# A change to a kernel

A Trainium2 kernel in Tile. Each change is traced through the code before it is run; then its result is given, and at the end why.

## The inputs

From the reference program:

~~~python
D_MODEL = 1024
BATCH = 1
SEQ = 512
DEPTH = 2
CHUNK = 64
HEAD_DIM = 64
N_HEADS_ATTN = 8
N_IDX_HEADS = 4
IDX_DIM = 64
TOPK_MAX = 256
Q_BLOCK = 64
N_HEADS_RET = 4
N_HEADS_MLSTM = 4
CONV_WIDTH = 4
ROPE_THETA = 10000.0
N_EXPERTS = 16
N_GROUPS = 4
EXPERTS_PER_GROUP = N_EXPERTS // N_GROUPS
TOP_K_EXPERTS = 2
D_FF_EXPERT = 256
LN_EPS = 1e-5
MIX_ATTN = N_HEADS_ATTN * HEAD_DIM
MIX_RET = N_HEADS_RET * HEAD_DIM
MIX_MLSTM = N_HEADS_MLSTM * HEAD_DIM
D_MIX = MIX_ATTN + MIX_RET + MIX_MLSTM
DEEPNORM_ALPHA = (2.0 * DEPTH) ** 0.25
DEEPNORM_BETA = (8.0 * DEPTH) ** -0.25
SPLIT_SIZES = (
    MIX_ATTN, MIX_ATTN, MIX_ATTN,
    N_IDX_HEADS * IDX_DIM, IDX_DIM, N_IDX_HEADS,
    MIX_RET, MIX_RET, MIX_RET, MIX_RET,
    MIX_MLSTM, MIX_MLSTM, MIX_MLSTM, MIX_MLSTM,
    N_HEADS_MLSTM, N_HEADS_MLSTM,
)
IN_PROJ_WIDTH = sum(SPLIT_SIZES)
SPLIT_OFFSETS = tuple(int(v) for v in np.cumsum((0,) + SPLIT_SIZES)[:-1])
SPLIT_POINTS = SPLIT_OFFSETS[1:]
B_CONV = 4
def setup_inputs(seed=0):
    out = dict(first_inputs(seed))
    for name, value in second_inputs(seed + 1).items():
        if name != "x":
            out[name + "_2"] = value
    return out
def setup_inputs(seed=0):
    import zlib
    import numpy as np
    out = dict(_drawn_inputs(seed))
    spreads = {}
    factors = {'i_bias': 48.627,
     'conv_b': 4.725,
     'rwkv_w1_2': 5.692,
     'rwkv_w2_2': 5.326,
     'rwkv_k_k_2': 3.105,
     'rwkv_ln_g_2': 3.053,
     'rwkv_ln_b_2': 6.87,
     'attn_q_g_2': 8.0,
     'attn_k_g_2': 8.0}
    for name, (base, spread) in spreads.items():
        noise = np.random.default_rng([zlib.crc32(name.encode()), seed]).standard_normal(out[name].shape)
        drawn = base * np.exp(spread * noise) if base else spread * noise
        out[name] = jnp.asarray(drawn.astype(out[name].dtype))
    for name, factor in factors.items():
        out[name] = (out[name] * factor).astype(out[name].dtype)
    return out
~~~

## The kernel

This version passes the check below. Parts that the changes do not touch are left out, as marked.

~~~python
import numpy as np
from contextlib import ExitStack, contextmanager
import concourse.bass as bass
import concourse.bacc as bacc
import concourse.tile as tile
from concourse import mybir
from concourse.bass_utils import run_bass_kernel_spmd
F32 = mybir.dt.float32
F32R = mybir.dt.float32r
I32 = mybir.dt.int32
U32 = mybir.dt.uint32
AF = mybir.ActivationFunctionType
OP = mybir.AluOpType
AX = mybir.AxisListType
PSUM = bass.MemoryType.PSUM
D = 1024
S = 512
# ... lines 18 to 22 left out
MXP = dict(g=2, s=4, t=2)
MXW = (22, 0)
WRAW = 3
MOEW = (3, 4)
BLK = 96
ODP = dict(g=3, s=3, t=2)
ODL = dict(lanes=2, every=2, room=2)
MXL = dict(lanes=3, every=1, room=1)
MIX_ORDER = (("r", 0), ("r", 1), ("a", 0), ("a", 1), ("m", 0), ("a", 2), ("m", 1), ("a", 3))
def wtiles(w, c=128):
    k, n = w.shape
# ... lines 34 to 36 left out
def constants():
# ... lines 38 to 40 left out
    c["ropesign"] = np.where(np.arange(128) // 32 % 2 == 0, f(-1.0), f(1.0))[:, None].astype(f)
# ... lines 42 to 48 left out
    tab = np.where((x - ki)[None] >= 0, tab, 0.0)
# ... lines 50 to 54 left out
    c["causneg"] = np.where(s[:, None] > s[None, :], f(NEG), f(0.0)).astype(f)
# ... lines 56 to 64 left out
    c["neginc"] = np.where(row <= t64, f(0.0), f(NEG)).astype(f)
# ... lines 66 to 80 left out
def layout(i):
# ... lines 82 to 85 left out
    a["pos"] = np.ascontiguousarray(i["positions"])
# ... lines 87 to 147 left out
    a["w_moe"] = wm
# ... lines 149 to 153 left out
class Net:
    def __init__(self, tc, I, ctx):
        self.tc, self.nc, self.I = tc, tc.nc, I
        self.ctx = ctx
        self.const = ctx.enter_context(tc.tile_pool(name="const", bufs=1))
        self.small = ctx.enter_context(tc.tile_pool(name="small", bufs=2))
        self.lnp = ctx.enter_context(tc.tile_pool(name="lnp", bufs=1))
        self.wp = ctx.enter_context(tc.tile_pool(name="wp", bufs=1))
# ... lines 162 to 175 left out
        dram = ctx.enter_context(tc.tile_pool(name="dram", bufs=1, space=bass.MemoryType.DRAM))
        self.hbuf = [dram.tile([S, D], F32, name=f"hbuf{l}") for l in range(2)]
        self.obuf = [dram.tile([128, S], F32, name=f"obuf{k}") for k in range(8)]
        self.xbuf = [dram.tile([D, S], F32, name=f"xbuf{n}") for n in range(3)]
        self.xres = dram.tile([D, S], F32, name="xres")
        self.gbuf = dram.tile([2, 4, S], F32, name="gbuf")
        self.ybuf = [dram.tile([2 * S, D], F32, name=f"ybuf{l}") for l in range(2)]
    def uid(self):
        self.n = getattr(self, "n", 0) + 1
        return self.n
    def tmp(self, bufs=8):
        return self.small.tile([128, S], F32, name="tmp", tag="tmp", bufs=bufs)
    def load(self, name, shape, ap=None, pool=None, eng=None):
        t = (pool or self.const).tile(shape, F32, name=f"c_{name}_{self.uid()}")
        (eng or self.nc.gpsimd).dma_start(t, self.I[name] if ap is None else ap)
        return t
    @contextmanager
    def psum(self, **banks):
        if getattr(self, "ps", None) is not None:
            self.ps_ctx.__exit__(None, None, None)
        old = getattr(self, "banks", None)
        def begin(b):
            self.banks = b
            self.ps_ctx = self.tc.tile_pool(name="ps", bufs=1, space=PSUM)
            self.ps = self.ps_ctx.__enter__()
        begin(banks)
        yield
        self.ps_ctx.__exit__(None, None, None)
        self.ps = None
        if old is not None:
            begin(old)
    def pt(self, tag):
        return self.ps.tile([128, 512], F32, name="ps_" + tag, tag="ps_" + tag, bufs=self.banks[tag])
    def weights(self, ap, n=1024, nk=8, pool=None, bufs=(WRAW, 3)):
        nc = self.nc
        raw = (pool or self.wp).tile([128, nk, n // nk], F32, name="wraw", tag="wraw", bufs=bufs[0])
        nc.sync.dma_start(raw, ap)
        return self.halves(raw, pool, bufs)
    def halves(self, raw, pool=None, bufs=(WRAW, 3)):
        nc = self.nc
        hi = (pool or self.wp).tile(list(raw.shape), F32R, name="whi", tag="whi", bufs=bufs[1])
        nc.scalar.activation(hi, raw, AF.Copy)
        lo = (pool or self.wp).tile(list(raw.shape), F32R, name="wlo", tag="wlo", bufs=bufs[1])
        nc.vector.tensor_tensor(lo, raw, hi.bitcast(F32), op=OP.subtract)
        return hi, lo
    def split(self, pool, src, name, shape):
        hi = pool.tile(shape, F32R, name=name + "hi")
        lo = pool.tile(shape, F32R, name=name + "lo")
        self.nc.scalar.activation(hi, src, AF.Copy)
        self.nc.vector.tensor_tensor(lo, src, hi.bitcast(F32), op=OP.subtract)
        return hi, lo
    def mm3(self, p, w, x, nk=8):
        nc = self.nc
        whi, wlo = w
        xhi, xlo = x
        for k in range(nk):
            for n, (a, b) in enumerate(((whi, xhi), (whi, xlo), (wlo, xhi))):
                nc.tensor.matmul(p, a[:, k, :], b[:, k, :], start=(k == 0 and n == 0), stop=(k == nk - 1 and n == 2))
    def gemm(self, wap, x, nk=8, n=1024):
        w = self.weights(wap, n, nk)
        p = self.pt("g")
        self.mm3(p, w, x, nk)
        return p
    def rope_tables(self):
        nc, I = self.nc, self.I
        with self.tc.tile_pool(name="rope", bufs=1) as tp:
            pos = tp.tile([128, S], I32, name="pos")
            nc.gpsimd.dma_start(pos, I["pos"].to_broadcast([128, S]))
            inv = self.load("invfreq", [128, 1], pool=tp)
            posf = tp.tile([128, S], F32, name="posf")
            nc.vector.tensor_copy(posf, pos)
# ... lines 247 to 251 left out
            nc.vector.tensor_scalar(n, n, MAGIC, None, op0=OP.subtract)
# ... lines 253 to 259 left out
            self.sin = self.first.tile([128, S], F32, name="sin")
            self.cos = self.first.tile([128, S], F32, name="cos")
# ... lines 262 to 268 left out
    def ada_begin(self):
        nc, I = self.nc, self.I
        self.cact = self.first.tile([128, D], F32, name="cact")
        nc.sync.dma_start(self.cact, I["c"].to_broadcast([128, D]))
        nc.scalar.activation(self.cact, self.cact, AF.Silu)
        self.mods = [self.first.tile([128, 48], F32, name=f"mod{l}") for l in range(2)]
        bias = [self.load("b_ada", [128, 48], I["b_ada"][l], pool=self.first) for l in range(2)]
# ... lines 276 to 279 left out
    def ada(self, pool, l, m, eng, bufs):
        raw = pool.tile([128, D], F32, name="adaw", tag="adaw", bufs=bufs)
        eng.dma_start(raw, self.I["w_ada"][l, m])
        self.nc.vector.tensor_tensor_reduce(raw, raw, self.cact, 1.0, self.bias[l][:, m:m + 1], op0=OP.mult, op1=OP.add,
                                            accum_out=self.mods[l][:, m:m + 1])
    def affine_split(self, pool, X, scale, shift, tag="h"):
        nc = self.nc
        hi = pool.tile([128, 8, S], F32R, name=tag + "hi", tag="acthi")
        lo = pool.tile([128, 8, S], F32R, name=tag + "lo", tag="actlo")
        for k in range(8):
            t = self.tmp()
            nc.vector.tensor_scalar(t, X[:, k, :], scale[:, k:k + 1], shift[:, k:k + 1], op0=OP.mult, op1=OP.add)
            nc.scalar.activation(hi[:, k, :], t, AF.Copy)
            nc.vector.tensor_tensor(lo[:, k, :], t, hi[:, k, :].bitcast(F32), op=OP.subtract)
        return hi, lo
# ... lines 295 to 307 left out
    def attend(self, t, q, k, v, bias, scale, out):
# ... lines 309 to 313 left out
        nm = self.small.tile([128, 2], F32, name="nm", bufs=4)
# ... lines 315 to 326 left out
    def attention(self, u, bias, scale):
# ... lines 328 to 331 left out
        on = self.w2().rearrange("p (t d) -> p t d", t=4)
        for hh in range(2):
            b = slice(64 * hh, 64 * hh + 64)
# ... lines 335 to 343 left out
    def weave(self, feeder, cores, lanes, every, room, side=iter(())):
        live, tick = [None] * lanes, 0
# ... lines 346 to 356 left out
        for _ in side:
            pass
    def mixers(self, l, h, res, gain, columns=(), debug=None):
        nc, I, tc = self.nc, self.I, self.tc
        small = self.small
        W = lambda j: self.gemm(I["w_in"][l, j], h)
        with ExitStack() as st:
# ... lines 364 to 377 left out
            r4 = slice(64, 68)
# ... lines 379 to 382 left out
            def index(u):
                for t in (3, 2, 1):
# ... lines 385 to 396 left out
                    for r in range(16):
                        m8 = small.tile([128, 8], F32, name="m8")
# ... lines 399 to 404 left out
            def gates(mix):
# ... lines 406 to 410 left out
                nc.vector.scalar_tensor_tensor(lf[r4], mix[r4], 0.0, t1[r4], op0=OP.min, op1=OP.subtract)
# ... lines 412 to 414 left out
                nc.vector.tensor_tensor(mix[r4], t1[r4], B[r4], op=OP.subtract)
# ... lines 416 to 430 left out
            def att_prep(u):
                m = u["m"]
                for n in ("k", "q"):
                    t = self.w2()
                    self.rope(W({"k": 3, "q": 7}[n] + m), t)
# ... lines 436 to 438 left out
                natural(W(11 + m), v)
# ... lines 440 to 445 left out
            def ret_prep(u):
                m = u["m"]
                for n, j in (("k", 17), ("q", 15)):
                    t = self.w2()
                    self.rope(W(j + m), t)
# ... lines 451 to 453 left out
                natural(W(19 + m), v)
                u["v"] = v
                yield
                p = W(21 + m)
# ... lines 458 to 463 left out
            def ret_core(u):
                q, k, v = u["q"], u["k"], u["v"]
                yr = self.w2().rearrange("p (i d) -> p i d", i=4)
                for hh in range(2):
                    b = slice(64 * hh, 64 * hh + 64)
# ... lines 469 to 492 left out
            def ml_prep(u):
                m = u["m"]
                for n, j in (("q", m), ("k", 2 + m)):
                    o = self.w2()
                    self.conv_silu(W(23 + j), cw, j, o, cb)
# ... lines 498 to 501 left out
                p = W(27 + m)
# ... lines 503 to 510 left out
                nc.scalar.activation(t1, W(29 + m), AF.Tanh, scale=0.5)
# ... lines 512 to 518 left out
            def ml_core(u):
                q, k, mv, mo = u["q"], u["k"], u["v"], u["o"]
                yn = A.tile([128, 4, 2, 65], F32, name="yn", tag="yn", bufs=1)
                for h2 in range(2):
                    hh = 2 * u["m"] + h2
                    b = slice(64 * h2, 64 * h2 + 64)
# ... lines 525 to 527 left out
                    for j in range(4):
                        dm = small.tile([128, 128], F32, name="dm")
# ... lines 530 to 551 left out
                den = small.tile([128, 4, 2], F32, name="den")
# ... lines 553 to 570 left out
            def feed():
                u = {"iq": [self.w2() for _ in range(2)], "ik": self.w2()}
                mix = self.w2()
                p = W(2)
# ... lines 575 to 577 left out
                for m in range(2):
                    self.rope(W(m), u["iq"][m])
# ... lines 580 to 595 left out
    def out_partial(self, w, units, nk, res, gain, debug=None):
        nc = self.nc
        while not all("done" in u for u in units if u["out"] < nk):
            yield
        self.o = self.pair("ohi", "olo")
        for k in range(nk):
# ... lines 602 to 604 left out
        for m in range(8):
# ... lines 606 to 609 left out
            p = self.gemm(w[m, :, 0:nk], tuple(x[:, 0:nk] for x in self.o), nk, 128 * nk)
# ... lines 611 to 616 left out
    def out_rest(self, units, nk, debug=None):
        for k in range(nk, 8):
            self.split_out(self.o, k, debug)
    def out_last(self, w, nk):
        n = 8 - nk
        per = 8 // n
        for m in range(8):
            if m % per == 0:
                ww = self.weights(w[m:m + per, :, nk:].rearrange("m p k c -> p m (k c)"), 1024, per)
            p = self.pt("g")
            self.mm3(p, tuple(x[:, m % per].rearrange("p (k c) -> p k c", k=n) for x in ww), tuple(x[:, nk:] for x in self.o), n)
            yield p
    def split_out(self, o, k, debug=None):
# ... lines 630 to 635 left out
        nc.vector.tensor_tensor(o[1][:, k, :], t, o[0][:, k, :].bitcast(F32), op=OP.subtract)
# ... lines 637 to 651 left out
    def open_group(self, p):
        n = p.shape[-1]
# ... lines 654 to 669 left out
    def center(self, X, m, st):
        self.nc.vector.tensor_tensor(X[:, m, :], X[:, m, :], st["mean"], op=OP.subtract)
        self.sumsq(st, X[:, m, :], m, True)
    def rstd(self, st, eps):
        v = self.small.tile([128, 4], F32, name="ln_v")
# ... lines 675 to 684 left out
    def fold(self, gain, bias, scale, shift, name):
        nc = self.nc
        a = self.small.tile([128, 8], F32, name=name + "_a")
        b = self.small.tile([128, 8], F32, name=name + "_b")
        nc.vector.tensor_tensor(a, gain, scale, op=OP.mult)
        nc.vector.tensor_tensor(b, bias, scale, op=OP.mult)
        nc.vector.tensor_tensor(b, b, shift, op=OP.add)
        return a, b
    def moe_consts(self):
        nc = self.nc
        F = self.first
# ... lines 696 to 698 left out
        self.before = self.load("before", [128, 128], pool=F)
        self.tokid = self.load("tokid", [128, 4, 16], pool=F)
        self.order = self.load("order", [128, 16], pool=F)
    def router(self, fa, fb):
        nc = self.nc
        w = self.lnp.tile([128, 8, 16], F32, name="wrf", tag="wrf")
        nc.vector.tensor_tensor(w, self.wr, fa[:, :, None].to_broadcast([128, 8, 16]), op=OP.mult)
        p = self.pt("t")
        nc.tensor.matmul(p[:, 0:128], self.mean, w.rearrange("p k e -> p (k e)"), start=True, stop=True)
        for m in range(8):
            nc.tensor.matmul(p[:, 128:144], fb[:, m:m + 1].to_broadcast([128, 128]), self.wr[:, m, :], start=(m == 0), stop=(m == 7))
        mu = self.small.tile([128, 16], F32, name="wmean")
        nc.vector.tensor_reduce(mu, p[:, 0:128].rearrange("p (k e) -> p e k", k=8), axis=AX.X, op=OP.add)
        nc.vector.tensor_tensor(w, w, mu[:, None, :].to_broadcast([128, 8, 16]), op=OP.subtract)
        cb = self.small.tile([128, 16], F32, name="cb")
        nc.vector.tensor_copy(cb, p[:, 128:144])
        diag = [self.tmp() for _ in range(2)]
        for m in range(8):
            nc.vector.tensor_scalar(diag[m // 4][:, (m % 4) * 128:(m % 4) * 128 + 128], self.ident, fa[:, m:m + 1], None, op0=OP.mult)
        fbr = [self.tmp() for _ in range(2)]
        for q in range(2):
            nc.scalar.activation(fbr[q], self.spread(fb[:, 4 * q:4 * q + 4]), AF.Copy)
        return w, cb, diag, fbr
    def logits(self, st, X, m, w):
        if m == 0:
            st["logits"] = self.pt("t")[0:16, :]
        self.nc.tensor.matmul(st["logits"], w[:, m, :], X[:, m, :], start=(m == 0), stop=(m == 7))
    def moe(self, l, X, st, diag, fbr, cb, lng, lnb, mod, st2, ctxpool):
        nc, I, tc, small = self.nc, self.I, self.tc, self.small
        act = ctxpool
        hbuf = self.hbuf[l]
        ybuf = self.ybuf[l]
# ... lines 731 to 736 stand in the diff
            for i in range(4):
                nc.tensor.transpose(pl[:, 16 * i:16 * i + 16], lT[:, i * 128:(i + 1) * 128], self.ident[0:16, 0:16])
            hn = act.tile([128, 4, 1024], F32, name="hn", tag="actlo")
            for m in range(8):
                self.center(X, m, st)
                p = self.pt("t")
                for i in range(4):
                    nc.tensor.matmul(p[:, i * 128:(i + 1) * 128], X[:, m, i * 128:(i + 1) * 128],
# ... lines 745 to 755 stand in the diff
            nc.vector.tensor_tensor(sc, sc, cb[:, None, :].to_broadcast([128, 4, 16]), op=OP.add)
            nc.scalar.activation(sc, sc, AF.Sigmoid)
            bi = T("bi")
            nc.vector.tensor_tensor(bi, sc, self.br[:, None, :].to_broadcast([128, 4, 16]), op=OP.add)
            b2 = bi.rearrange("p i (x two) -> p (i x) two", two=2)
            A, B = T("A", (128, 32)), T("B", (128, 32))
            nc.vector.tensor_tensor(A, b2[:, :, 0], b2[:, :, 1], op=OP.max)
            nc.vector.tensor_tensor(B, b2[:, :, 0], b2[:, :, 1], op=OP.min)
            A2 = A.rearrange("p (x two) -> p x two", two=2)
            B2 = B.rearrange("p (x two) -> p x two", two=2)
            m1, m2, u = T("m1", (128, 16)), T("m2", (128, 16)), T("u", (128, 16))
            nc.vector.tensor_tensor(m1, A2[:, :, 0], A2[:, :, 1], op=OP.max)
            nc.vector.tensor_tensor(m2, A2[:, :, 0], A2[:, :, 1], op=OP.min)
            nc.vector.tensor_tensor(u, B2[:, :, 0], B2[:, :, 1], op=OP.max)
            nc.vector.tensor_tensor(m2, m2, u, op=OP.max)
            nc.vector.tensor_tensor(m1, m1, m2, op=OP.add)
            def first_max(v, n, name):
                mx = T(name + "m", (128, 4))
                oh = T(name, (128, 4, n))
                od = self.order[:, None, :n].to_broadcast([128, 4, n])
                nc.vector.tensor_reduce(mx, v, axis=AX.X, op=OP.max)
                nc.vector.tensor_tensor(oh, v, mx[:, :, None].to_broadcast([128, 4, n]), op=OP.is_equal)
                nc.vector.tensor_tensor(oh, oh, od, op=OP.mult)
                nc.vector.tensor_reduce(mx, oh, axis=AX.X, op=OP.max)
                nc.vector.tensor_tensor(oh, od, mx[:, :, None].to_broadcast([128, 4, n]), op=OP.is_equal)
                return oh
            og = first_max(m1.rearrange("p (i g) -> p i g", i=4), 4, "og")
# ... lines 783 to 788 left out
            o1 = first_max(bm, 16, "o1")
            nc.vector.scalar_tensor_tensor(bm, o1, -2.0e30, bm, op0=OP.mult, op1=OP.add)
            o2 = first_max(bm, 16, "o2")
            sel = T("sel")
            nc.vector.tensor_tensor(sel, o1, o2, op=OP.add)
            info = T("info", (128, 4, 16, 3))
            w = T("w")
            nc.vector.tensor_tensor(w, sc, sel, op=OP.mult)
            ws = T("ws", (128, 4))
            nc.vector.tensor_reduce(ws, w, axis=AX.X, op=OP.add)
            nc.vector.reciprocal(ws, ws)
            nc.vector.tensor_tensor(info[:, :, :, 2], w, ws[:, :, None].to_broadcast([128, 4, 16]), op=OP.mult)
            nc.vector.tensor_copy(info[:, :, :, 0], self.tokid)
            nc.vector.scalar_tensor_tensor(info[:, :, :, 1], o2, float(S), self.tokid, op0=OP.mult, op1=OP.add)
            pb = self.pt("s")
            self_flat = sel.rearrange("p i e -> p (i e)")
            nc.tensor.matmul(pb[:, 0:64], self.before, self_flat, start=True, stop=True)
            nc.tensor.matmul(pb[:, 64:128], self.ones[:, 0:128], self_flat, start=True, stop=True)
            pos = T("pos")
            tot = T("tot")
            nc.vector.tensor_copy(pos, pb[:, 0:64].rearrange("p (i e) -> p i e", i=4))
            nc.vector.tensor_copy(tot, pb[:, 64:128].rearrange("p (i e) -> p i e", i=4))
            for i in range(1, 4):
                nc.vector.tensor_tensor(pos[:, i, :], pos[:, i, :], tot[:, i - 1, :], op=OP.add)
                nc.vector.tensor_tensor(tot[:, i, :], tot[:, i, :], tot[:, i - 1, :], op=OP.add)
            nc.vector.scalar_tensor_tensor(pos, pos, 1.0, sel, op0=OP.add, op1=OP.mult)
            nc.vector.tensor_scalar(pos, pos, -1.0, None, op0=OP.add)
            most = T("most", (128, 1))
# ... lines 817 to 822 stand in the diff
            def collect(pos_e, info_e, x, shift):
                pi = self.pt("s")
                for i in range(4):
# ... lines 826 to 834 stand in the diff
                                             bounds_check=S - 1, oob_is_err=False)
                return {"ids": ids, "gw": gw, "x": x}
            def turn(u):
                x = u["x"]
                xhi = P.tile([128, 8, BLK], F32R, name="xhi", tag="xhi", bufs=2)
                xlo = P.tile([128, 8, BLK], F32R, name="xlo", tag="xlo", bufs=2)
                for q in range(2):
                    p = self.pt("t")
                    for k in range(4):
                        nc.tensor.transpose(p[:, k * BLK:(k + 1) * BLK], x[:, (4 * q + k) * 128:(4 * q + k + 1) * 128],
                                            self.ident[0:BLK, 0:BLK])
                    c = slice(4 * q, 4 * q + 4)
                    pr = p[:, 0:4 * BLK].rearrange("p (k t) -> p k t", k=4)
                    nc.scalar.activation(xhi[:, c, :], pr, AF.Copy)
                    nc.vector.tensor_tensor(xlo[:, c, :], pr, xhi[:, c, :].bitcast(F32), op=OP.subtract)
                u["xT"] = xhi, xlo
            def up(u, wunit):
                xhi, xlo = u["xT"]
                pg = self.pt("g")[0:BLK]
                for half in range(2):
                    c = slice(256 * half, 256 * half + 256)
                    for q in range(2):
                        whi, wlo = wunit(2 * half + q)
                        for k in range(4):
                            for n, (a, b) in enumerate(((xhi, whi), (xlo, whi), (xhi, wlo))):
                                nc.tensor.matmul(pg[:, c], a[:, 4 * q + k, :], b[:, k * 256:(k + 1) * 256],
                                                 start=(q == 0 and k == 0 and n == 0), stop=(q == 1 and k == 3 and n == 2))
                gs = P.tile([BLK, 256], F32, name="gs", tag="gs", bufs=2)
                nc.scalar.activation(gs, pg[:, 0:256], AF.Silu)
                nc.vector.scalar_tensor_tensor(gs, pg[:, 256:512], u["gw"], gs, op0=OP.mult, op1=OP.mult)
                u["gs"] = gs
            def flip(u):
                gs = u["gs"]
                p = self.pt("t")
                for k in range(2):
                    nc.tensor.transpose(p[:, k * BLK:(k + 1) * BLK], gs[:, k * 128:(k + 1) * 128], self.ident[0:BLK, 0:BLK])
                ghi = P.tile([128, 2 * BLK], F32R, name="ghi", tag="ghi", bufs=2)
                glo = P.tile([128, 2 * BLK], F32R, name="glo", tag="glo", bufs=2)
                nc.scalar.activation(ghi, p[:, 0:2 * BLK], AF.Copy)
                nc.vector.tensor_tensor(glo, p[:, 0:2 * BLK], ghi.bitcast(F32), op=OP.subtract)
                u["g"] = ghi, glo
            def down(u, wunit):
                ghi, glo = u["g"]
                py = [self.pt("g")[0:BLK], self.pt("g")[0:BLK]]
                for k in range(2):
                    whi, wlo = wunit(4 + k)
                    c = slice(BLK * k, BLK * k + BLK)
                    for n, (a, b) in enumerate(((ghi, whi), (glo, whi), (ghi, wlo))):
                        for z in range(2):
                            nc.tensor.matmul(py[z], a[:, c], b[:, 512 * z:512 * z + 512],
                                             start=(k == 0 and n == 0), stop=(k == 1 and n == 2))
                y = P.tile([BLK, 1024], F32, name="y", tag="y", bufs=2)
                nc.scalar.activation(y[:, 0:512], py[0], AF.Copy)
# ... lines 888 to 893 stand in the diff
                    pe = P.tile([128, 4], F32, name="pe")
                    nc.vector.tensor_copy(pe, pos[:, :, bass.ds(e, 1)].rearrange("p i e -> p (i e)"))
                    ie = P.tile([128, 4, 3], F32, name="ie")
# ... lines 897 to 918 stand in the diff
                    down(U[e - 1], W(e - 1))
                if e == 0:
                    fx = [small.tile([128, 8], F32, name=f"fx{n}") for n in range(2)]
                    nc.vector.tensor_scalar(fx[0], lng, ALPHA, None, op0=OP.mult)
                    nc.vector.tensor_scalar(fx[1], lnb, ALPHA, None, op0=OP.mult)
                    rb = self.spread(v, "s")
                    for m in range(8):
                        nc.vector.scalar_tensor_tensor(X[:, m, :], X[:, m, :], fx[0][:, m:m + 1], rb, op0=OP.mult, op1=OP.mult)
                        nc.scalar.activation(X[:, m, :], X[:, m, :], AF.Identity, bias=fx[1][:, m:m + 1])
            flip(U[15])
            down(U[15], W(15))
        with tc.tile_pool(name="comb", bufs=1) as P:
            for q in range(4):
                t = P.tile([128, 2, 4, 256], F32, name=f"yn{q}")
                for n in range(2):
                    nc.sync.dma_start(t[:, n], ybuf.rearrange("(c i p) n -> c p i n", p=128, c=2)[n, :, :, 256 * q:256 * q + 256])
                nc.vector.tensor_tensor(t[:, 0], t[:, 0], t[:, 1], op=OP.add)
                for m in (2 * q, 2 * q + 1):
                    p = self.pt("t")
                    c = slice(128 * (m % 2), 128 * (m % 2) + 128)
                    self.transposes(p, lambda i: t[:, 0, i, c])
                    self.residual(X, m, p, mod[:, 40:48], X[:, m, :], st2, True)
    def weights1(self, ap, pool=None, bufs=(WRAW, 3)):
        hi, lo = self.weights(ap, pool=pool, bufs=bufs)
        return hi.rearrange("p k n -> p (k n)"), lo.rearrange("p k n -> p (k n)")
    def rms_split(self, X, g, st, tag="n"):
        nc = self.nc
        rb = self.spread(self.rstd(st, 1e-6))
        hi, lo = self.pair(tag + "hi", tag + "lo")
        for k in range(8):
            t = self.tmp()
            nc.vector.scalar_tensor_tensor(t, X[:, k, :], g[:, k:k + 1], rb, op0=OP.mult, op1=OP.mult)
            nc.scalar.activation(hi[:, k, :], t, AF.Copy)
            nc.vector.tensor_tensor(lo[:, k, :], t, hi[:, k, :].bitcast(F32), op=OP.subtract)
        return hi, lo
    def split_rows(self, t, k, hl):
        nc = self.nc
        nc.scalar.activation(hl[0][:, k, :], t, AF.Copy)
# ... lines 957 to 973 stand in the diff
        tl = lambda: self.w2().rearrange("p (c t) -> p c t", c=8)
        eye = self.masks[:, 8, :]
        def each(out, a, b):
            for x in range(8):
                for r in (slice(0, 64), slice(64, 128)):
                    nc.tensor.matmul(out[r, x, :], a[r, x, :], eye[r] if b is None else b[r, x, :], start=True, stop=True)
        def bank():
            return self.pt("s").rearrange("p (c t) -> p c t", c=8)
        Sv = tl()
        nc.vector.tensor_tensor(Sv, NT, bc(self.masks[:, 0, :]), op=OP.mult)
        nc.vector.tensor_tensor(Sv, Sv, bc(eye), op=OP.add)
        p = bank()
        each(p, Sv, None)
        Tv = tl()
        nc.scalar.activation(Tv, p, AF.Copy)
        yield
        for n in range(1, 6):
            off = tl()
            nc.vector.tensor_tensor(off, NT, bc(self.masks[:, n, :]), op=OP.mult)
            p = bank()
            each(p, off, Tv)
            Y = off
            nc.vector.tensor_tensor(Y, p, bc(eye), op=OP.add)
            yield
            if n < 5:
                p2 = bank()
                each(p2, Sv, Y)
# ... lines 1001 to 1030 left out
        nc, I, tc = self.nc, self.I, self.tc
# ... lines 1032 to 1061 left out
    def lora(self):
        nc, I, h = self.nc, self.I, self.h
        mu = self.rw["mu"]
        for n in range(2):
            raw = self.wp.tile([128, 8, 128], F32, name="wraw", tag="wraw", bufs=WRAW)
            nc.sync.dma_start(raw, I["lora_w"][n])
            wb = self.wp.tile([128, 8, 128], F32, name="wraw", tag="wraw", bufs=WRAW)
            for q, c in ((0, slice(0, 64)), (1, slice(64, 128))) if n == 0 else ((2, slice(0, 128)),):
                nc.vector.tensor_tensor(wb[:, :, c], raw[:, :, c], mu[:, q, :, None].to_broadcast([128, 8, c.stop - c.start]),
                                        op=OP.mult)
            nc.vector.tensor_tensor(raw, raw, wb, op=OP.subtract)
            pb = self.pt("g")
            self.mm3(pb, self.halves(wb), h)
# ... lines 1075 to 1078 left out
            self.mm3(pa, self.halves(raw), h)
# ... lines 1080 to 1097 left out
    def rwkv_prep(self, u):
# ... lines 1099 to 1103 left out
        c = slice(128 * m, 128 * m + 128)
        AT = self.w4().rearrange("p (z t) -> p z t", z=2)
        mixed = []
        for n in range(3):
# ... lines 1108 to 1112 left out
            nc.vector.tensor_tensor(o, xs[:, 0:S], xs[:, 1:], op=OP.subtract)
# ... lines 1114 to 1150 left out
        nc.vector.tensor_tensor(e, cs, sg, op=OP.subtract)
# ... lines 1152 to 1156 left out
        eL = self.small.tile([128, 8], F32, name="rw_eL", bufs=4)
# ... lines 1158 to 1165 left out
    def rwkv_core(self, u):
# ... lines 1167 to 1170 left out
        c = slice(128 * m, 128 * m + 128)
        halves = (slice(0, 64), slice(64, 128))
        v3 = lambda x: x.rearrange("p (c t) -> p c t", c=8)
        N = lambda: self.w2().rearrange("p (j h t) -> p j h t", j=4, h=2)
        flat = lambda x: x.rearrange("p j h t -> p (j h) t")
        def scores(x, ma, mr):
            for hh in range(2):
                pv = self.pt("s").rearrange("p (j z t) -> p j z t", j=4, z=2)
                for ch in range(8):
                    cc = slice(64 * ch, 64 * ch + 64)
                    nc.tensor.matmul(pv[halves[ch % 2], ch // 2], x[halves[hh], cc], AT[halves[hh], :, cc], start=True, stop=True)
# ... lines 1182 to 1189 left out
        def each(out, pairs, c2s=(0, 1)):
            for j in range(4):
                for hh in range(2):
                    for c2 in c2s:
                        q = halves[c2]
# ... lines 1195 to 1201 left out
        iv = self.invert(flat(NT), inv)
# ... lines 1203 to 1225 left out
        each(lambda j, hh, c2: p[halves[c2], j, hh], [(ka, vn)])
# ... lines 1227 to 1233 left out
        for q in range(2):
            p = self.pt("s").rearrange("p (j h z) -> p j h z", j=2, h=2)
            for j in range(2):
                for hh in range(2):
                    for c2 in range(2):
                        rr = halves[c2]
# ... lines 1240 to 1244 left out
        He, GT, QT = flat(kn), flat(bn), flat(NT)
        pc = [self.pt("s").rearrange("p (z j d) -> p z j d", z=2, j=4) for _ in range(2)]
        for c2 in range(2):
            each(lambda j, hh, c2: pc[c2][halves[hh], 0, j], [(bn, U0), (kn, vn)], (c2,))
            each(lambda j, hh, c2: pc[c2][halves[hh], 1, j], [(Wn, bn)], (c2,))
# ... lines 1250 to 1255 left out
        def chain(ch):
            pz = self.pt("s")
            for hh in range(2):
                rr = halves[hh]
# ... lines 1260 to 1263 left out
        for c2 in range(2):
            p = self.pt("s")[:, :256].rearrange("p (j d) -> p j d", j=4)
            each(lambda j, hh, c2: p[halves[hh], j], [(Wn, br)], (c2,))
# ... lines 1267 to 1270 left out
        each(lambda j, hh, c2: p[halves[c2], j, hh], [(kr, vn), (br, U0)])
        y = flat(ka)
        nc.scalar.activation(y, flat(p), AF.Copy)
# ... lines 1274 to 1282 left out
        for hh in range(2):
            pz = self.pt("s")[:, :256].rearrange("p (j d) -> p j d", j=4)
            for ch in range(8):
                if ch:
                    nc.tensor.matmul(pz[halves[ch % 2], ch // 2], QT[halves[hh], ch, :], Z[halves[hh], ch, :],
# ... lines 1288 to 1302 left out
    def head_norm2(self, y, eps, factor=1.0):
        nc = self.nc
        s = self.small.tile([128, 8], F32, name="hn_s")
        nc.vector.tensor_reduce(s, y, axis=AX.X, op=OP.add)
        nc.vector.tensor_scalar(s, s, 1.0 / 64, None, op0=OP.mult)
        nc.vector.tensor_tensor(y, y, s[:, :, None].to_broadcast([128, 8, 64]), op=OP.subtract)
        sq = self.tmp().rearrange("p (g d) -> p g d", g=8)
        nc.scalar.activation(sq, y, AF.Square)
        v = self.small.tile([128, 8], F32, name="hn_v")
# ... lines 1312 to 1316 left out
        nc, I, d = self.nc, self.I, self.gd
# ... lines 1318 to 1327 left out
    def gdn_consts(self, A):
        nc, I, d = self.nc, self.I, self.gd
# ... lines 1330 to 1332 left out
        rb, ra = slice(0, 4), slice(32, 36)
# ... lines 1334 to 1374 left out
    def gdn_prep(self, u):
        nc, d, pr = self.nc, self.gd, u["m"]
        v3 = lambda z: z.rearrange("p (c t) -> p c t", c=8)
        KQ = [self.w4().rearrange("p (c z t) -> p c z t", c=8, z=2) for _ in range(2)]
# ... lines 1379 to 1412 left out
    def gdn_core(self, u):
        nc, d, pr = self.nc, self.gd, u["m"]
        rb, ra = slice(0, 4), slice(32, 36)
        G, gl, psel, ng = d["G"], d["gl"], d["psel"], d["ng"]
        KQ, VP = u["KQ"], u["VP"]
        halves = (slice(0, 64), slice(64, 128))
# ... lines 1419 to 1425 left out
        sc = self.small.tile([128, 4, 8], F32, name="gd_sc")
# ... lines 1427 to 1431 left out
        nc.vector.tensor_tensor(E, v3(pg), nat[:, 1, :, None].to_broadcast([128, 8, 64]), op=OP.subtract)
# ... lines 1433 to 1438 left out
        for q in range(2):
            c4 = slice(4 * q, 4 * q + 4)
            p = self.pt("s")
            pv = p.rearrange("p (c z t) -> p c z t", c=4, z=2)
            for cc in range(4):
                for hh in range(2):
                    nc.tensor.matmul(pv[halves[hh], cc], KQ[hh][:, 4 * q + cc, 0, :], KQ[hh][:, 4 * q + cc], start=True, stop=True)
# ... lines 1446 to 1455 left out
        for q in range(2):
            c4 = slice(4 * q, 4 * q + 4)
            p = self.pt("s")
            pv = p.rearrange("p (c t) -> p c t", c=4)
            for cc in range(4):
                for hh in range(2):
                    nc.tensor.matmul(pv[halves[hh], cc, :], KQ[hh][:, 4 * q + cc, 0, :], self.ident, start=True, stop=True)
# ... lines 1463 to 1478 left out
        for ch in range(8):
            if ch:
                pk = self.pt("s")
                for hh in range(2):
                    nc.tensor.matmul(pk[halves[hh], 0:128], KQ[hh][:, ch, 0, :], St[:, hh, :], start=True, stop=True)
                rhs = quarter()
                nc.vector.scalar_tensor_tensor(rhs, pk[:, 0:128], nb[:, ch:ch + 1], vb[:, ch, :], op0=OP.mult, op1=OP.add)
                for hh in range(2):
                    nc.tensor.matmul(pk[halves[hh], 128:256], KQ[hh][:, ch, 1, :], St[:, hh, :], start=True, stop=True)
# ... lines 1488 to 1493 left out
            for r in halves:
# ... lines 1495 to 1498 left out
            if ch < 7:
                pz = [self.pt("s") for _ in range(2)]
                for hh in range(2):
                    r = halves[hh]
# ... lines 1503 to 1512 left out
            for r in halves:
# ... lines 1514 to 1519 left out
        v = self.small.tile([128, 8], F32, name="gd_v")
# ... lines 1521 to 1542 left out
    def odd(self, h, debug=None):
        nc, I, tc, small = self.nc, self.I, self.tc, self.small
        W = lambda j: self.gemm(I["attn_w"][j], h)
        with ExitStack() as st:
# ... lines 1547 to 1557 left out
            def prep(u):
                m = u["m"]
                rns = []
                for n in range(2):
                    p = W(3 * m + n)
# ... lines 1563 to 1577 left out
                nc.scalar.activation(t1, W(3 * m + 2), AF.Copy)
# ... lines 1579 to 1597 left out
    def ffn(self, i, X, h, st):
        nc, I, tc = self.nc, self.I, self.tc
        with tc.tile_pool(name="ffn", bufs=1) as P:
            v = self.rstd(st, 1e-6)
            nc.vector.tensor_tensor(v, v, v, op=OP.mult)
            r2 = P.tile([128, S], F32, name="r2")
            nc.scalar.activation(r2, self.spread(v), AF.Copy)
            for half in range(2):
                fhi = P.tile([128, 16, S], F32R, name="fhi", tag="fhi")
                flo = P.tile([128, 16, S], F32R, name="flo", tag="flo")
                for j in range(16):
# ... lines 1609 to 1613 left out
                    nc.vector.tensor_tensor(flo[:, j, :], t, fhi[:, j, :].bitcast(F32), op=OP.subtract)
                for m in range(8):
                    p = self.pt("g")
                    for q in range(2):
                        whi, wlo = self.weights(I["mlp_w2"][i, 2 * half + q, m])
# ... lines 1619 to 1625 left out
    def ple(self, i, X, act, st, gains):
        nc, I, tc = self.nc, self.I, self.tc
        with tc.tile_pool(name="ple", bufs=1) as P:
            pT = self.load("pT", [128, 2, S], I["pT"][i], pool=P)
            ps = self.split(P, pT, "pT", [128, 2, S])
            pp = P.tile([128, 8, S], F32, name="pp")
            s2 = {}
            for q in range(2):
                w = self.weights(I["ple_p"][i, :, 4 * q:4 * q + 4].rearrange("p m k c -> p (m k) c"))
                for m in range(4):
                    p = self.pt("g")
                    self.mm3(p, (w[0][:, 2 * m:2 * m + 2], w[1][:, 2 * m:2 * m + 2]), ps, nk=2)
# ... lines 1638 to 1642 left out
            hi = act.tile([128, 8, S], F32R, name="xhi2", tag="acthi")
            lo = act.tile([128, 8, S], F32R, name="xlo2", tag="actlo")
            for k in range(8):
                nc.scalar.activation(hi[:, k, :], X[:, k, :], AF.Copy)
                nc.vector.tensor_tensor(lo[:, k, :], X[:, k, :], hi[:, k, :].bitcast(F32), op=OP.subtract)
            for m in range(8):
                p = self.gemm(I["ple_w"][i, m], (hi, lo))
# ... lines 1650 to 1655 left out
    def forward(self, out):
        tc, I = self.tc, self.I
        self.act = self.ctx.enter_context(tc.tile_pool(name="act", bufs=1))
        self.ng = {(n, l): self.load(f"norm_g", [128, 8], I["norm_g"][l, n], pool=self.lnp) for n in range(3) for l in range(2)}
        with tc.tile_pool(name="first", bufs=1) as self.first:
            h = self.first_block()
        self.second_block(h, out)
    def pair(self, hi, lo):
        return (self.act.tile([128, 8, S], F32R, name=hi, tag="acthi"), self.act.tile([128, 8, S], F32R, name=lo, tag="actlo"))
    def rows(self, t):
        return t.rearrange("(k p) n -> p k n", p=128)
    def first_block(self):
        nc, I, tc, act, vw = self.nc, self.I, self.tc, self.act, self.rows
# ... lines 1669 to 1671 left out
        with tc.tile_pool(name="ada", bufs=1) as PA:
# ... lines 1673 to 1676 left out
        ln = {(n, l): self.load(f"{n}", [128, 8], I[n][l], pool=self.first)
              for n in ("ln_mix_g", "ln_mix_b", "ln_ffn_g", "ln_ffn_b") for l in range(2)}
        with tc.tile_pool(name="X", bufs=1) as PX:
# ... lines 1680 to 1682 left out
        fx = [self.first.tile([128, 8], F32, name=f"fx{n}") for n in range(2)]
# ... lines 1684 to 1688 left out
        for l in range(2):
            mod = mods[l]
            self.mixers(l, h, back[l], mod[:, 16:24], [(l, m) for m in range(16, 48)] + [(1, m) for m in range(16) if l == 0])
            with tc.tile_pool(name="X", bufs=1) as PX:
# ... lines 1693 to 1696 left out
                wr, cb, diag, fbr = self.router(fa, fb)
# ... lines 1698 to 1703 left out
                self.moe(l, X, st, diag, fbr, cb, g, b, mod, st2, act)
# ... lines 1705 to 1726 left out
    def second_block(self, h, out):
        nc, I, tc, act, vw, ng = self.nc, self.I, self.tc, self.act, self.rows, self.ng
        for i in range(2):
            (self.even if i == 0 else self.odd)(h)
            with tc.tile_pool(name="X", bufs=1) as PX:
# ... lines 1732 to 1754 left out
def kernel(**inputs):
    arrays = layout({k: np.asarray(v) for k, v in inputs.items()})
    nc = bacc.Bacc("TRN2", target_bir_lowering=False, num_devices=1)
    I = {k: nc.dram_tensor(k, v.shape, mybir.dt.from_np(v.dtype), kind="ExternalInput").ap() for k, v in arrays.items()}
# ... lines 1759 to 1763 left out
~~~

## The check

Each version is built for the chip and then run in the instruction-level simulator with its race detector on. The run must end, and the outputs must be finite and agree with the reference within bounds. A version can fail by a data race, a semaphore race, a deadlock, NaN or inf, wrong values, a read of memory that it has not written, or a refusal by the build. The simulator fills memory that was never written with NaN and refuses most reads of bytes that still belong to an earlier tile. Tile gives a tile its slot at its first write; tiles of one tag take their slots in the order in which the code first writes them, while other ready work may be reordered; a deadlock over slots is found when the kernel is built.

## Change 1, to the kernel above

~~~diff
--- before.py
+++ after.py
@@ -731,6 +731,8 @@
         with ExitStack() as es:
             P = es.enter_context(tc.tile_pool(name="moe", bufs=1))
             T = lambda n, shape=(128, 4, 16), dt=F32: P.tile(list(shape), dt, name=n)
+            W = lambda e: (lambda u: self.weights1(I["w_moe"][l, e, u], P if u < 4 else None, MOEW if u < 4 else (WRAW, 3)))
+            early = [W(0)(u) for u in range(4)]
             lT = self.tmp()[0:16]
             nc.scalar.activation(lT, st["logits"], AF.Copy)
             pl = self.pt("g")[:, 0:64]
@@ -745,11 +747,6 @@
                                      diag[m // 4][:, (m % 4) * 128:(m % 4) * 128 + 128], start=True, stop=True)
                 nc.scalar.activation(hn[:, :, m * 128:(m + 1) * 128], p.rearrange("p (i c) -> p i c", i=4), AF.Copy)
             v = self.rstd(st, 1e-5)
-            for i in range(4):
-                for q in range(2):
-                    c = slice(512 * q, 512 * q + 512)
-                    nc.vector.scalar_tensor_tensor(hn[:, i, c], hn[:, i, c], v[:, i:i + 1], fbr[q], op0=OP.mult, op1=OP.add)
-                nc.sync.dma_start(hbuf[128 * i:128 * i + 128], hn[:, i, :])
             sc = T("sc")
             nc.vector.tensor_tensor(sc, pl.rearrange("p (i e) -> p i e", i=4), v[:, :, None].to_broadcast([128, 4, 16]),
                                     op=OP.mult)
@@ -817,6 +814,11 @@
             nc.vector.tensor_reduce(most, tot[:, 3, :], axis=AX.X, op=OP.max)
             flag = T("flag", (128, 1), I32)
             nc.vector.tensor_copy(flag, most)
+            for i in range(4):
+                for q in range(2):
+                    c = slice(512 * q, 512 * q + 512)
+                    nc.vector.scalar_tensor_tensor(hn[:, i, c], hn[:, i, c], v[:, i:i + 1], fbr[q], op0=OP.mult, op1=OP.add)
+                nc.sync.dma_start(hbuf[128 * i:128 * i + 128], hn[:, i, :])
             xg = [P.tile([BLK, 1024], F32, name=f"xg{n}") for n in range(3)]
             for t in xg:
                 nc.gpsimd.memset(t, 0.0)
@@ -826,9 +828,9 @@
                     oh = P.tile([128, BLK], F32, name="oh", tag="oh", bufs=4)
                     nc.vector.tensor_scalar(oh, self.iota[:, 0:BLK], float(shift), pos_e[:, i:i + 1], op0=OP.add, op1=OP.is_equal)
                     nc.tensor.matmul(pi[0:BLK, 0:3], oh, info_e[:, i, :], start=(i == 0), stop=(i == 3))
-                ids = P.tile([BLK, 2], U32, name="ids", tag="ids", bufs=4)
+                ids = P.tile([BLK, 2], U32, name="ids", tag="ids", bufs=5)
                 nc.vector.tensor_scalar(ids, pi[0:BLK, 0:2], float(FAR), None, op0=OP.add)
-                gw = P.tile([BLK, 1], F32, name="gw", tag="gw", bufs=4)
+                gw = P.tile([BLK, 1], F32, name="gw", tag="gw", bufs=5)
                 nc.vector.tensor_copy(gw, pi[0:BLK, 2:3])
                 nc.gpsimd.indirect_dma_start(out=x, out_offset=None, in_=hbuf,
                                              in_offset=bass.IndirectOffsetOnAxis(ap=ids[:, 0:1], axis=0),
@@ -888,6 +890,9 @@
                 nc.scalar.activation(y[:, 512:1024], py[1], AF.Copy)
                 nc.gpsimd.indirect_dma_start(out=ybuf, out_offset=bass.IndirectOffsetOnAxis(ap=u["ids"][:, 1:2], axis=0),
                                              in_=y, in_offset=None, bounds_check=2 * S - 1, oob_is_err=False)
+            U = [None] * 16
+            first = lambda e: collect(pos[:, :, e], info[:, :, e, :], xg[e % 3], 0)
+            U[0], U[1], U[2] = first(0), first(1), first(2)
             many = nc.values_load(flag[0:1, 0:1], min_val=0, max_val=S)
             with tc.If(many > BLK):
                 with tc.For_i(0, 16, 1) as e:
@@ -897,22 +902,18 @@
                     nc.vector.tensor_copy(ie, info[:, :, bass.ds(e, 1), :].rearrange("p i e c -> p i (e c)"))
                     wu = lambda u: self.weights1(I["w_moe"][l, bass.ds(e, 1), u].rearrange("e p n -> (e p) n"))
                     for b in range(1, -(-S // BLK)):
-                        u = collect(pe, ie, xg[0], BLK * b)
+                        u = collect(pe, ie, hn[0:BLK, 0, :], BLK * b)
                         turn(u)
                         up(u, wu)
                         flip(u)
                         down(u, wu)
-            U = [None] * 16
-            W = lambda e: (lambda u: self.weights1(I["w_moe"][l, e, u], P if u < 4 else None, MOEW if u < 4 else (WRAW, 3)))
-            first = lambda e: collect(pos[:, :, e], info[:, :, e, :], xg[e % 3], 0)
-            U[0], U[1] = first(0), first(1)
             turn(U[0])
             for e in range(16):
-                up(U[e], W(e))
+                up(U[e], W(e) if e else lambda u: early[u])
                 if e:
                     flip(U[e - 1])
-                if e < 14:
-                    U[e + 2] = first(e + 2)
+                if e < 13:
+                    U[e + 3] = first(e + 3)
                 if e < 15:
                     turn(U[e + 1])
                 if e:
@@ -957,17 +958,15 @@
         nc.vector.tensor_tensor(hl[1][:, k, :], t, hl[0][:, k, :].bitcast(F32), op=OP.subtract)
     def rsqrt(self, v):
         nc = self.nc
-        n = v.shape[1]
-        y = self.small.tile([128, 64], F32, name="rsq_y")[:, :n]
-        t = self.small.tile([128, 64], F32, name="rsq_t")[:, :n]
+        y = self.small.tile([128, 64], F32, name="rsq_y")[:, :v.shape[1]]
+        t = self.small.tile([128, 64], F32, name="rsq_t")[:, :v.shape[1]]
         yi = y.bitcast(I32)
         nc.vector.tensor_scalar(yi, v.bitcast(I32), 1, None, op0=OP.arith_shift_right)
         nc.vector.tensor_scalar(yi, yi, -1.0, float(0x5F3759DF), op0=OP.mult, op1=OP.add)
-        for _ in range(3):
+        for n in range(3):
             nc.vector.tensor_tensor(t, y, y, op=OP.mult)
             nc.vector.scalar_tensor_tensor(t, t, -0.5, v, op0=OP.mult, op1=OP.mult)
-            nc.vector.scalar_tensor_tensor(y, t, 1.5, y, op0=OP.add, op1=OP.mult)
-        nc.vector.tensor_copy(v, y)
+            nc.vector.scalar_tensor_tensor(y if n < 2 else v, t, 1.5, y, op0=OP.add, op1=OP.mult)
     def invert(self, NT, out):
         nc = self.nc
         bc = lambda t: t[:, None, :].to_broadcast([128, 8, 64])
~~~

### Trace

1. Hunks.
- H1: `W` moves up; `early` loads units 0 to 3 of expert 0 into pool `P` (tags wraw, 3 slots; whi and wlo, 4 slots).
- H2/H3: the `hn` scaling and the `hbuf` stores move to after `flag`.
- H4: tags `ids`, `gw` go from 4 to 5 slots.
- H5: `first(0..2)` move before `tc.If`; they write `xg[0..2]`, `ids`, `gw` and PSUM tag s.
- H6: the branch gathers into `hn[0:BLK, 0, :]`; `up(U[0])` uses `early`; prefetch distance goes from 2 to 3.
- H7: the last step of `rsqrt` writes `v`; the copy is dropped.

2. `early` slots. `MOEW = (3, 4)`. Units 0, 1, 2 take wraw slots 0 to 2. Unit 3 needs slot 0, freed once `halves` has read raw 0; those reads depend only on the DMA. whi and wlo hold four tiles in four slots until `up(U[0], ...)`, which stands after the `If`. Does the branch want a fifth? Its `wu` calls `weights1` without a pool, so `(pool or self.wp)` selects `self.wp`. Different slots; no cycle. `up` calls `wunit(2 * half + q)`, values 0 to 3, all inside `early`. `down(U[0], W(0))` uses units 4 and 5 from `wp`. For e=1, `W(1)(0)` waits for the release of `early[0]` by the matmuls of `up(U[0])`, earlier in the code.

3. Moved scaling. Between the old and new place the printed lines read `pl`, `v`, `sc` and routing tiles, not `hn`; lines 783 to 788 are left out. `v` is read again in `self.spread(v, "s")` and is not written in between. The stores precede every `collect`, so each gather `in_=hbuf` follows them through the DRAM tile.

4. Does `fbr` living longer starve tag `tmp` (8 slots)? `diag` holds 2, `fbr` 2, `lT` 1. `fbr` was already live through `center` and `rstd`. The added span is the routing code, whose printed SBUF tiles come from `T(...)` in `P`. The peak count is unchanged.

5. `xg` rotation by hand. Before the loop: `first(0..2)` fill `xg[0..2]`, then `turn(U[0])` reads `xg[0]`.
- e=0: `first(3)` writes `xg[0]`; `turn(U[0])` already stands before it. Then `turn(U[1])`.
- e=1: `first(4)` writes `xg[1]`, read by `turn(U[1])` in trip 0.
- e=6: `first(9)` writes `xg[0]`, last read by `turn(U[6])` in trip 5.
- e=12: `first(15)` writes `xg[0]`, after `turn(U[12])` in trip 11. `turn(U[15])` comes at e=14.
Every overwrite follows its reader in the code, on one tile, so Tile's write-after-read wait covers the gather.

6. `ids` count outside the branch. `ids[e]` is last read by the scatter in `down(U[e])`, in trip e+1, after `first(e+4)`. Trip 0: ids 0 to 3 live, 4 slots. Trip 1: `first(4)` comes before `down(U[0])`: ids 0 to 4, 5 slots. Trip 2: ids 0 was released by `down(U[0])` at the end of trip 1, so `first(5)` finds ids 1 to 4 live plus itself: 5. Trip 12: ids 11 to 15: 5. This equals `bufs=5`. `gw[e]` ends in `up(U[e])`, so it needs at most 4.

7. `ids` inside the branch. ids 0, 1, 2 are held across the `If`, leaving 2 slots. The loop runs b = 1 to 5 (`-(-512 // 96)` = 6). Each `collect` is followed by its own `turn`, `up`, `flip`, `down`, none of which needs another `ids` tile, so one free slot suffices. The same holds for `gw`. `xhi`, `gs`, `ghi`, `y` are untouched before the branch, since `turn(U[0])` stays after it. Each `pi` of tag s is consumed at once by the VectorE lines writing `ids` and `gw`.

8. New gather target. The branch cannot use `xg[0]`, which now holds expert 0's rows. `hn[0:BLK, 0, :]` has shape [96, 1024] in F32, starts at partition 0 and spans 4096 contiguous bytes per partition, like an `xg` tile. It is SBUF, legal for the indirect DMA and as a transpose input. With `oob_is_err=False` some rows are not written; are they then unwritten memory? `nc.scalar.activation(hn[:, :, m * 128:(m + 1) * 128], ...)` for m = 0 to 7 writes all of `hn` under this name, so skipped rows hold finite values. Their scatter index carries the same `FAR` offset, so `bounds_check=2 * S - 1` drops them.

9. Can the branch's gather overwrite `hn[:, 0, :]` while the store to `hbuf[0:128]` still reads it? The gather reads `hbuf`, which all four stores write, so it waits on their completion; it also writes the tile they read. The Trainium skill, in "DMA: Bandwidth & Descriptors", states that only the completion semaphore orders one DMA behind another, and Tile places that wait from the dependency. After the stores no printed line needs the old contents of `hn`. Successive b trips: `turn(u)` reads `hn` before the next `collect` writes it. Tag `actlo` is next taken after `moe`; `turn` and `up` use tags in `P`.

10. Scatter order. The branch handles positions 96 and up, the main loop 0 to 95; rows of `ybuf` are disjoint and both scatters keep their code order.

11. `rsqrt`. Dropping `n = v.shape[1]` frees the name for the loop. Trips n=0, 1 write `y`. Trip n=2: `t = y*y`, then `t = (t * -0.5) * v` reads `v`, then `v = (t + 1.5) * y`. The write of `v` follows its last read and the value equals the old third `y`. The old copy wrote the same access pattern in F32. `rstd` takes `v` from `small`, in SBUF; other callers are left out. With `v` as output instead of `y`, the two SBUF inputs remain `t` and `y`, both at partition 0.

12. Space. One more slot each for `ids` (8 bytes per partition) and `gw` (4 bytes), before padding. The weight tags of `P` keep their counts. The total cannot be formed from the printed lines.

13. Weighing. No certain fault was found: the slot counts close at exactly 5 (step 6), the rotation closes (step 5), and `rsqrt` is equivalent. The riskiest new access is the gather into `hn[0:BLK, 0, :]` inside the dynamic loop; it is closed by `in_=hbuf`, which places it behind the `hbuf` stores, and by the full write of `hn` in the m loop. The remaining risks, in order, are a slot deadlock from tiles held across the `If` and a space refusal. The version is expected to pass.

Verdict before the run: it passes the check (chance of passing: 80 in 100).

### Result

The version deadlocked.

~~~text
DeadlockException: Deadlock detected!
Tile whi_4560 (needed by I-4561, InstActivation from kernel.py::217) is waiting for a slot of tag 'whi' (without tag= or offset=, a tile's tag is its name) of pool 'moe' (bufs=4); all of that tag's slots are held by whi_3351, whi_3357, whi_3363, whi_3369.
Tile wraw_4612 (needed by I-4613, InstDMACopy from kernel.py::212) is waiting for a slot of tag 'wraw' (without tag= or offset=, a tile's tag is its name) of pool 'moe' (bufs=3); all of that tag's slots are held by wraw_4558, wraw_4576, wraw_4594.
Tile ids_3686 (needed by I-3656, BassTileConditionalBlock from kernel.py::897) is waiting for a slot of tag 'ids' (without tag= or offset=, a tile's tag is its name) of pool 'moe' (bufs=5); only 3 of that tag's slots are held (by ids_3595, ids_3615, ids_3635), but this control-flow block can't start until as many are free as its body uses.
If the tiles on a line above must be live at the same time, raise bufs= for their tag or give some of them another tag.
  line 1759, in kernel: with tile.TileContext(nc) as tc:
~~~

## Trying a fix

The last tile line names the root: the conditional block I-3656 (line 897) needs slots of tag `ids`, of which ids_3595, ids_3615 and ids_3635 are held. These are the tiles of `first(0)`, `first(1)`, `first(2)`, which change 1 moved before `tc.If`; their scatters in `down` stand after it. The body makes five `ids` tiles, for b = 1 to 5, and likely claims all five slots at once; two are free. Step 7 counted one as enough. The `whi` line follows: the four `early` tiles wait for `up(U[0], ...)`, behind the block; the `wraw` line waits on those splits. `gw` has the same count. The branch needs slots that no prefetched tile holds, so separate branch tags keep the three early collects and their distance.

~~~diff
--- before.py
+++ after.py
@@ -829,7 +829,7 @@
                     nc.vector.tensor_scalar(oh, self.iota[:, 0:BLK], float(shift), pos_e[:, i:i + 1], op0=OP.add, op1=OP.is_equal)
                     nc.tensor.matmul(pi[0:BLK, 0:3], oh, info_e[:, i, :], start=(i == 0), stop=(i == 3))
-                ids = P.tile([BLK, 2], U32, name="ids", tag="ids", bufs=5)
+                ids = P.tile([BLK, 2], U32, name="ids", tag="idsb" if shift else "ids", bufs=2 if shift else 5)
                 nc.vector.tensor_scalar(ids, pi[0:BLK, 0:2], float(FAR), None, op0=OP.add)
-                gw = P.tile([BLK, 1], F32, name="gw", tag="gw", bufs=5)
+                gw = P.tile([BLK, 1], F32, name="gw", tag="gwb" if shift else "gw", bufs=2 if shift else 5)
                 nc.vector.tensor_copy(gw, pi[0:BLK, 2:3])
                 nc.gpsimd.indirect_dma_start(out=x, out_offset=None, in_=hbuf,
~~~

The branch calls `collect` with `shift` of at least 96, so it takes only `idsb` and `gwb`, which nothing holds at its start. Two slots suffice for its five sequential groups, as they do for `xhi` and `gs`. Outside, `ids` still peaks at five and `gw` stays below five. The new risks are four small slots in a space total that cannot be formed, and a fault around the gather into `hn` that the deadlock hid. Both look small. Chance of passing: 85 in 100.

The patched version passed the check.

The pass confirms that branch tags of their own end the wait and that two slots each admit the block; the patch cures the fault, though it was not run on a chip. It costs four small slots and leaves at most two branch `ids` tiles live, against four before change 1. Eight slots on the shared tags, three held plus five, is another likely cure, not run. Neither retag was tested alone.

## Why change 1 failed

The deciding rule comes from the message, not from a skill page: a control-flow block starts only when as many slots of a tag are free as its body uses for the tiles that it first writes, whatever order the body would reuse them in. The demand never exceeds the slots of the tag: five such tiles passed on 4 slots before the change and on 2 in the patched version. Before the change `first(0)` stood after the branch, so at entry no tile of the main loop held a slot of `ids` or `gw`.

On a chip. The build stops while the instructions are being ordered, so no program exists and nothing reaches a chip.

The trace in hindsight. Step 7 reached the place and closed it wrongly: "none of which needs another `ids` tile, so one free slot suffices. The same holds for `gw`." It counted slots instruction by instruction, as in straight-line code, and assumed without checking that a `tc.If` body can start on one free slot and recycle it.

The step had written down both the tiles held across the branch and the slots left. What it lacked was the question of what the block as a whole asks for at entry.

Step 13's "the slot counts close at exactly 5" holds only for the main loop of step 6. It listed this deadlock as a leftover risk, not as the finding.

To carry over. When tiles are first written before a `tc.If` or another control-flow block and their last readers stand after it, check every tag of theirs that the block's body also allocates. Compare the slots free at entry with the body's use of that tag as a whole block, not one tile at a time.
